# A change to a kernel

A Trainium2 kernel in Tile. Each change is traced through the code before it is run; then its result is given, and at the end why.

## The inputs

From the reference program:

~~~python
D_MODEL = 1024
BATCH = 1
SEQ = 1024
DEPTH = 1
DEC_BATCH = 8
DEC_SEQ = 4
PAST_LEN = 8192
PAGE_SIZE = 128
A_WIDTH = D_MODEL // 2
A_GROUPS = 4
A_GROUP_DIM = A_WIDTH // A_GROUPS
CHUNK = 128
B_HEADS = 8
HEAD_DIM = 64
B_WIDTH = B_HEADS * HEAD_DIM
KV_HEADS = 2
GQA = B_HEADS // KV_HEADS
BLOCK = 64
N_SELECT = 16
WINDOW = 512
CMP_HIDDEN = HEAD_DIM
N_KV_SLOTS = 6
N_PAGED_SLOTS = 4
QBLOCK = 128
D_FF = ((8 * D_MODEL // 3) + 127) // 128 * 128
CONV_W = 3
EPS = 1e-6
NEG = -1e30
FORCE_SCORE = 1e4
PAD_POS = -(2 ** 30)
KV_COLS = N_KV_SLOTS * KV_HEADS * HEAD_DIM
IN_COLS = 2 * A_WIDTH + B_WIDTH + KV_COLS + 3 * B_HEADS + 2 * D_MODEL
SPLIT_IDX = (2 * A_WIDTH, 2 * A_WIDTH + B_WIDTH, 2 * A_WIDTH + B_WIDTH + KV_COLS,
             2 * A_WIDTH + B_WIDTH + KV_COLS + 3 * B_HEADS)
kernel_name = "hybrid_gmlp_nsa_convffn_adaln_step"
~~~

The reference program's inputs, by name, type and shape:

~~~text
x_prompt: float32 [1, 1024, 1024]
x_sample: float32 [8, 4, 1024]
cache_kv: float32 [1, 640, 128, 4, 2, 64]
state_kv_win: float32 [1, 8, 512, 2, 2, 64]
state_ffn_conv: float32 [1, 8, 2, 5632]
page_table: int32 [8, 64]
c_prompt: float32 [1, 1024]
c_sample: float32 [8, 1024]
w_ada: float32 [1, 1024, 6144]
b_ada: float32 [1, 6144]
g_norm1: float32 [1, 1024]
w_in: float32 [1, 1024, 4376]
ln_v_g: float32 [1, 512]
ln_v_b: float32 [1, 512]
w_spatial: float32 [1, 4, 128, 128]
b_spatial: float32 [1, 4, 128]
cmp_pe: float32 [1, 2, 64, 64]
cmp_w1: float32 [1, 2, 64, 64, 64]
cmp_b1: float32 [1, 2, 64]
cmp_w2: float32 [1, 2, 64, 64]
cmp_b2: float32 [1, 2, 64]
w_branch_a: float32 [1, 512, 1024]
w_branch_b: float32 [1, 512, 1024]
w_out: float32 [1, 1024, 1024]
g_norm2: float32 [1, 1024]
w_up: float32 [1, 1024, 5632]
w_conv: float32 [1, 3, 5632]
b_conv: float32 [1, 5632]
w_down: float32 [1, 2816, 1024]
g_final: float32 [1024]
~~~

## The kernel

This version passes the check below. Parts that the changes do not touch are left out, as marked.

~~~python
from contextlib import ExitStack
import concourse.bass as bass
import concourse.tile as tile
from concourse import mybir
F32 = mybir.dt.float32
F32R = mybir.dt.float32r
BF = mybir.dt.bfloat16
I32 = mybir.dt.int32
AF = mybir.ActivationFunctionType
OP = mybir.AluOpType
AX = mybir.AxisListType
PSUM = bass.MemoryType.PSUM
R = 1056
# ... lines 14 to 19 stand in the diff
US = 2265
S2, S3 = 4, 2
EARLY = 8
TILES = (4, 5, 1, 6, 0, 7, 2, 3)
YP = (0, 1, 3, 5, 7), (2, 5)
VD = (0, 2, 4, 6, 8)
SCALE = {1: "dppd", 2: "ppddppdd"}
THIRD = (0, 1)
PAIRS = (0, 4, 1, 5, 2, 6, 3, 7) + tuple(range(8, 22))
class TP:
# ... lines 30 to 32 left out
    def __call__(self, shape, dt=F32, tag=None, bufs=None):
        TP.count += 1
        kw = {"name": f"t{TP.count}"}
        if tag is not None:
# ... lines 37 to 39 left out
    def release(self):
        self.pool.release()
def step_kernel(tc, A):
# ... lines 43 to 45 left out
    def mm(out, lhsT, rhs, start, stop, skip=False):
        m, n = lhsT.shape[-1], rhs.shape[-1] if len(rhs.shape) == 2 else rhs.shape[-1] * rhs.shape[-2]
        spent[0] += n * m * 4 / 128 if lhsT.dtype == F32 else n
        return pe.matmul(out, lhsT, rhs, start=start, stop=stop, skip_group_check=skip)
# ... lines 50 to 57 left out
    def new_pool(name, side=None):
        kw = {} if side is None else {"side": side}
        return TP(tc.alloc_tile_pool(name=name, bufs=1, reuse_waits="tile", **kw))
# ... lines 61 to 64 left out
    def pA():
        return psum([128, 512], F32, "A", 4)
    def pT():
        return psum([128, 512], F32, "T", 2)
    def pU():
# ... lines 70 to 74 left out
    C = new_pool("consts")
    C2 = new_pool("consts2", "right")
    S = new_pool("slots")
    NS = 24
    def slot(dt=F32):
        return S([128, R], dt, "S", NS)
    ident = C([128, 128])
    pool.memset(ident, 1.0)
    pool.affine_select(out=ident, in_=ident, pattern=[[-1, 128]], compare_op=OP.is_equal,
                       fill=0.0, base=0, channel_multiplier=1)
# ... lines 85 to 90 left out
    pool.affine_select(out=maskb[:, 0:128], in_=maskb[:, 0:128], pattern=[[1, 128]],
                       compare_op=OP.is_gt, fill=NEG, base=0, channel_multiplier=-1)
    pool.affine_select(out=maskb[:, 128:256], in_=maskb[:, 128:256], pattern=[[-1, 128]],
                       compare_op=OP.is_ge, fill=NEG, base=0, channel_multiplier=1)
    rep = C2([128, 128])
    pool.memset(rep, 0.0)
    for kk in range(-3, 4):
        pool.affine_select(out=rep, in_=rep, pattern=[[-1, 128]], compare_op=OP.not_equal,
                           fill=1.0, base=32 * kk, channel_multiplier=1)
# ... lines 100 to 105 left out
    pool.affine_select(out=cmp01, in_=cmp01, pattern=[[128, 8], [-64, 16]], compare_op=OP.is_ge,
                       fill=0.0, base=1 - 64, channel_multiplier=1)
    cmpadd = C2([128, 8, 16], BF)
    dve.tensor_scalar(cmpadd, cmp01, -1.0, -NEG, op0=OP.add, op1=OP.mult)
    tmpi = new_pool("ints", "right")
    pi = tmpi([128, 1], I32)
    pool.iota(pi, pattern=[[0, 1]], base=0, channel_multiplier=1)
    ci = tmpi([128, 128], I32)
    pool.iota(ci, pattern=[[1, 128]], base=0, channel_multiplier=0)
# ... lines 115 to 165 left out
    tmpi.release()
    W = new_pool("weights", "right")
    wq, RAWS = sync, 4
    R1 = new_pool("r1", "right")
    R0 = new_pool("r0")
    hblk = R1([32, 2, 64])
    pool.memset(hblk, 1.0)
    pool.affine_select(out=hblk, in_=hblk, pattern=[[-16, 2], [0, 64]], compare_op=OP.is_ge,
                       fill=0.0, base=0, channel_multiplier=1)
    pool.affine_select(out=hblk, in_=hblk, pattern=[[16, 2], [0, 64]], compare_op=OP.is_ge,
                       fill=0.0, base=15, channel_multiplier=-1)
    cT = R0([128, 8, 9])
    sync.dma_start(cT, A["cT"])
    X = R0([128, 8, R])
    xs = [X[:, k] for k in range(8)]
    def x_load(c):
        a, b = CH[c]
        for k in (0, 4):
            sync.dma_start(X[:, k:k + 4, a:b], A["xT"][k:k + 4, :, a:b].rearrange("k p r -> p k r"))
# ... lines 185 to 193 left out
    act.activation(th, cT, AF.Tanh, scale=0.5)
# ... lines 195 to 197 left out
    WP = 524
    def ada_load(ch, raw, per, queue):
        tiles = []
        for p0 in range(0, 8, per):
            t = raw()
            queue.dma_start(t, A["w_ada"][ch][:, p0 * 512:(p0 + per) * 512])
            tiles.append(t)
        return tiles
    def ada_chunk(ch, tiles, per, own, bank, bank2):
        ps = bank()
# ... lines 208 to 213 left out
        yield act.copy(modev, ps)
# ... lines 215 to 225 left out
    def row_sums(pv, ts):
        w = ts[0].shape[1]
        for i in range(-(-w // 128)):
            n = min(128, w - 128 * i)
            for k, t in enumerate(ts):
                m = mm(pv[0:n, i:i + 1], t[:, 128 * i:128 * i + n], ones, k == 0, k == len(ts) - 1)
        return m
    def rstd_rows(acc, a, b, pv=None):
        w = b - a
        m1 = None
        if pv is None:
            pv = pT()
# ... lines 238 to 247 left out
        pr = pU()
# ... lines 249 to 253 left out
    def newton_rsqrt(v, n):
# ... lines 255 to 260 left out
        roots.append(dve.scalar_tensor_tensor(y, t, 1.5, y, op0=OP.add, op1=OP.mult))
        return y
    def modulate(t, f, scale, shift, a, b, eng=dve):
        e = min(b, NP) - a
        act.activation(t[:, 0:e], t[:, 0:e], AF.Identity, scale=scale[:, f, 0:1], bias=shift[:, f, 0:1])
        if b > NP:
            ts = t[:, e:b - a].rearrange("p (b t) -> p b t", t=4)
            eng.tensor_tensor(ts, ts, scale[:, f, 1:9, None].to_broadcast([128, 8, 4]), op=OP.mult)
            eng.tensor_tensor(ts, ts, shift[:, f, 1:9, None].to_broadcast([128, 8, 4]), op=OP.add)
    def split(t, hi, lo):
        act.copy(hi, t)
        dve.tensor_tensor(lo, t, hi.bitcast(F32), op=OP.subtract)
    RB = R0([128, R])
    def x_stats(c):
# ... lines 275 to 280 left out
        pv = pT()
        row_sums(pv, sq[0:1])
        act.copy(RB[:, a:b], rstd_rows(None, a, b, pv)[0])
# ... lines 284 to 287 left out
    def wload(src, n):
        raw = W([128, WP], F32, "raw", RAWS)[:, 0:n]
        wq.dma_start(raw, src)
        hi = W([128, WP], F32R, "hi", 4)[:, 0:n]
        lo = W([128, WP], F32R, "lo", 4)[:, 0:n]
        split(raw, hi, lo)
        return hi, lo
    def rows_weights(ch):
        return [wload(A["w_rows"][ch][:, p0 * 262:(p0 + 2) * 262], 524) for p0 in range(0, 8, 2)]
    half = lambda: slot()[:, 0:1024]
# ... lines 298 to 300 left out
    for n, ch in enumerate((0, 2, 1, 3)):
        if n < 2:
            x_stats(n + 1)
        for _ in ada_chunk(ch, early[ch], 2, lambda: slot()[:, 0:512], pU, pT):
# ... lines 305 to 312 left out
    w1s = [slot() for _ in range(4)]
# ... lines 314 to 331 left out
    hh = [slot(F32R) for _ in range(8)]
    hl = [slot(F32R) for _ in range(8)]
    def h_tile(k, a, b):
        t = xs[k][:, a:b]
        e = min(b, NP) - a
        if k % 3 == 1:
            act.activation(t[:, 0:e], t[:, 0:e], AF.Identity, scale=A1[k // 4][:, k % 4, 0:1], bias=B1[:, k, 0:1])
        else:
            dve.tensor_scalar(t[:, 0:e], t[:, 0:e], A1[k // 4][:, k % 4, 0:1], B1[:, k, 0:1], op0=OP.mult, op1=OP.add)
        if b > NP:
            ts = t[:, e:b - a].rearrange("p (b t) -> p b t", t=4)
            dve.tensor_tensor(ts, ts, A1[k // 4][:, k % 4, 1:9, None].to_broadcast([128, 8, 4]), op=OP.mult)
            dve.tensor_tensor(ts, ts, B1[:, k, 1:9, None].to_broadcast([128, 8, 4]), op=OP.add)
        hi = act.copy(hh[k][:, a:b], t)
        return hi, (pool if k % 3 == 2 else dve).tensor_tensor(hl[k][:, a:b], t, hh[k][:, a:b].bitcast(F32),
                                                                 op=OP.subtract)
    def weights_t(src, K):
        hi, lo = [], []
        for p0 in range(0, K, 4):
            n = min(4, K - p0)
            a, b = wload(src[:, p0 * 128:(p0 + n) * 128], n * 128)
            for i in range(n):
                hi.append(a[:, i * 128:(i + 1) * 128])
                lo.append(b[:, i * 128:(i + 1) * 128])
        return hi, lo
    def products(w, xh, xl, a, b, evac, behind=(), bank=pA):
        ps = bank()[:, 0:b - a]
        K = len(xh)
        for k in reversed(range(K)):
            with ExitStack() as queue:
                for step, ins in behind:
                    if K - 1 - k >= step:
# ... lines 364 to 368 left out
    def dense(src, K, xh, xl, evac, load_weights=weights_t):
        w = load_weights(src, K)
        for a, b in CH:
            products(w, xh, xl, a, b, evac)
# ... lines 373 to 378 left out
    def rows(ch, steps=[(tt, k) for tt in range(9) for k in range(8)]):
        hi, lo = [], []
        for a, b in wr:
            for i in range(2):
                hi.append(a[:, i * 262:(i + 1) * 262])
                lo.append(b[:, i * 262:(i + 1) * 262])
        banks = {}
        for tt, k in steps:
            n = 128 if tt < 8 else 32
            c0 = tt * 128
            x0 = min(c0, R - 128)
            if k == 0:
                banks[tt] = pA()[:, 0:262]
            ps = banks[tt]
            mm(ps, hh[k][:, x0:x0 + 128], hi[k], k == 0, False)
            mm(ps, hh[k][:, x0:x0 + 128], lo[k], False, False)
            mm(ps, hl[k][:, x0:x0 + 128], hi[k], False, k == 7)
# ... lines 396 to 399 left out
            if ch < 2:
                if ch == 0 and tt in VD:
                    dve.tensor_copy(vn[tt][:, ch * 256:(ch + 1) * 256], ps[:, 0:256])
                else:
                    act.copy(vn[tt][:, ch * 256:(ch + 1) * 256], ps[:, 0:256])
# ... lines 405 to 408 left out
            act.copy(rk, ps[:, 0:256])
# ... lines 410 to 413 left out
                continue
            if tt < 8:
                v = rk.rearrange("p (s h e d) -> p s h e d", s=2, h=2, e=2)
                for be in range(2):
                    for dh in range(2):
# ... lines 419 to 425 stand in the diff
    def w1(d, s):
        return w1s[d // 8][:, (d % 8) * 128 + 64 * s:(d % 8) * 128 + 64 * s + 64]
    b1t = C2([128, 1])
    pages, starts, freed = ([], [], []), [], {}
    def load_pages(items, after=None, share=(1, 4, 6), depth=2):
        for n in range(0, len(items), 4):
# ... lines 432 to 440 left out
            with ExitStack() as order:
                if len(before) >= depth:
                    order.enter_context(tc.issue_after(before[-depth].ins))
                if own and after is not None:
                    order.enter_context(tc.issue_after(after.ins))
                rs = load()
            for (dst, src, _), r in zip(items[n:n + 4], rs):
                d = queue.dma_start(dst, src[bass.ds(r, 1)].rearrange("g p c -> p (g c)"))
            before.append(d)
            starts.append(d)
    hidden = []
# ... lines 452 to 459 stand in the diff
    def compress(n):
        if n not in paged:
            compress_load(n)
        st, home = paged.pop(n)
        ps = pU()
        for d in range(32):
            for s in range(2):
                m = mm(ps[64 * s:64 * s + 64, 0:128], w1(d, s),
                       st[:, :, s * 128 + 4 * d:s * 128 + 4 * d + 4], d == 0, d == 31)
            if d == 0 and hidden:
                compress_end(m)
        return n, ps, home
    def compress_act(n, ps, home):
        g = small(128, "pa", 3).rearrange("p (h c) -> p h c", h=2) if n == 15 else PG([128, 2, 64], F32, "g", 1)
        freed[home] = act.activation(g.rearrange("p h n -> p n h"), ps[:, 0:128].rearrange("p (n h) -> p n h", h=2),
                                     AF.Gelu_apprx_tanh, bias=b1t)
        hidden.append((n, g))
    def compress_end(m=None, bank=None):
# ... lines 478 to 480 left out
        pt = (bank or (pT if n >= 14 else pU))()
# ... lines 482 to 490 left out
    last = []
# ... lines 492 to 494 left out
    for c in range(3):
        with behind(last):
            for k in range(8):
                last = h_tile(k, *CH[c])
        rows(2, [(tt, k) for h in (range(4), range(4, 8)) for tt in range(3 * c, 3 * c + 3) for k in h])
    R0.release()
    PG = new_pool("pages")
    with behind(last):
# ... lines 503 to 505 left out
    first = compress(0)
# ... lines 507 to 510 left out
    ps = pU()
# ... lines 512 to 518 left out
    pt = pT()
# ... lines 520 to 523 left out
                          b2k[64 * h:64 * h + 64], None, op0=OP.add)
    pt = pT()
    mm(pt[0:32, 0:64], gp[64:128], w2[64:128, 1], True, True)
    vt = R1([32, 64])
    dve.tensor_tensor(vt, pt[0:32, 0:64], b2v[0:32, 0], op=OP.add)
    for j in range(4):
# ... lines 530 to 535 stand in the diff
    vn = [RV([128, 512]) for _ in range(8)] + [RV([32, 512])]
    lng = after(RV2([128, 512], F32, "sg", 2))
    lnb = after(RV2([128, 512], F32, "sg", 2))
    sync.dma_start(lng, bass.AP(tensor=A["ln"].tensor, offset=A["ln"].offset, ap=[[0, 128], [1, 512]]))
    sync.dma_start(lnb, bass.AP(tensor=A["ln"].tensor, offset=A["ln"].offset + 512, ap=[[0, 128], [1, 512]]))
    wspf = after(RV2([128, 512]))
    wsp = wspf.rearrange("p (g t) -> p g t", g=4)
    sync.dma_start(wsp, A["wspT"])
    pool.affine_select(out=wsp, in_=wsp, pattern=[[0, 4], [1, 128]], compare_op=OP.is_ge,
                       fill=0.0, base=0, channel_multiplier=-1)
    bspf = after(RV2([128, 512]))
    bsp = bspf.rearrange("p (g t) -> p g t", g=4)
    sync.dma_start(bsp, bass.AP(tensor=A["b_sp"].tensor, offset=A["b_sp"].offset,
                                ap=[[0, 128], [128, 4], [1, 128]]))
    wsp4 = RV2([32, 4, 4])
    for b in range(8):
        sync.dma_start(wsp4[4 * b:4 * b + 4], A["wspT"][0:4, :, 0:4])
    wsps = RV2([32, 4, 8, 4])
# ... lines 554 to 564 stand in the diff
        n = 128 if tt < 8 else 32
        st = RV2([128, 6], F32, "bn", 2)[0:n]
        dve.bn_stats(st, vn[tt])
        dve.bn_aggr(mv[0:n, tt], st)
    vv = C2([128, 9])
    dve.tensor_scalar(vv, mv[:, :, 1], EPS, None, op0=OP.add)
    y = newton_rsqrt(vv, 9)
    for tt in range(9):
        n = 128 if tt < 8 else 32
        dve.tensor_scalar(vn[tt], vn[tt], mv[0:n, tt, 0:1], y[0:n, tt:tt + 1],
                          op0=OP.subtract, op1=OP.mult)
        dve.tensor_tensor(vn[tt], vn[tt], lng[0:n], op=OP.mult)
        dve.tensor_tensor(vn[tt], vn[tt], lnb[0:n], op=OP.add)
    sync.dma_start(A["o_vch"], vn[8])
    act.activation(G[:, 0:8], G[:, 0:8], AF.Tanh, scale=0.5)
    act.activation(G[0:32, 8], G[0:32, 8], AF.Tanh, scale=0.5)
    dve.tensor_scalar(G[:, 0:8], G[:, 0:8], 0.5, 0.5, op0=OP.mult, op1=OP.add)
# ... lines 582 to 593 stand in the diff
        dense(A["w_t"][j], 8, hh, hl,
              lambda a, b, ps, u=u: act.activation(u[:, a:b], ps, AF.Gelu_apprx_tanh))
        for s in range(3):
            w = 512 if s < 2 else 32
            ps = pT()
            tmp = RV2([128, 512], F32, "sg", 2)
# ... lines 600 to 604 left out
                                  bsp[:, j, None, :].to_broadcast([128, 4, 128]), op=OP.add)
            else:
                mm(ps[:, 0:32], vn[8][:, 128 * j:128 * j + 128], wsps[:, j].rearrange("p b t -> p (b t)"), True, True)
                dve.tensor_tensor(tmp[:, 0:32].rearrange("p (b t) -> p b t", t=4),
                                  ps[:, 0:32].rearrange("p (b t) -> p b t", t=4),
# ... lines 610 to 642 stand in the diff
    YCW = C2([128, 2, 128])
    def small(w, tag, bufs):
        return C2([128, w], F32, tag, bufs)
    def blocks(gr, bank):
        pt = bank()
# ... lines 648 to 651 left out
        dve.tensor_reduce(GR[:, gr], gt, axis=AX.X, op=OP.add)
        g4 = small(4, "pg", 1)
        dve.tensor_scalar(g4, cg4, GR[:, gr, 1:2], None, op0=OP.mult)
        ps = bank()
        for i in range(4):
            b = 4 * gr + i
            mm(ps[32 * i:32 * i + 32, 0:128], QB[:, b].rearrange("p h t g -> p (h t g)"), kc_of(b), True, True)
        nm = small(1, "ps", 3)
        dve.tensor_reduce(nm, ps[:, 0:128], axis=AX.X, op=OP.max, negate=True)
# ... lines 661 to 667 left out
        yield US * 6
# ... lines 669 to 688 left out
        act.copy(pct, pt[:, 0:128])
        yield US * 8
# ... lines 691 to 697 left out
        for i in range(4):
            mm(po[32 * i:32 * i + 32, 0:128], pct[:, 32 * i:32 * i + 32], vc_of(4 * gr + i), True, True)
        oc = small(128, "pa", 3)
        dve.tensor_scalar(oc, po[:, 0:128], GR[:, gr, 0:1], None, op0=OP.mult)
        yield US * 2.5
# ... lines 703 to 727 stand in the diff
    KH, KL = [], []
    def key_tiles(j):
        k0, k1 = slot(F32R), slot(F32R)
        l0, l1 = slot(F32R), KX([128, NP], F32R) if j else slot(F32R)
        f = kr_of[j][:, 0:NP]
        for h, k, l in ((0, k0, l0), (1, k1, l1)):
            own, other = slice(64 * h, 64 * h + 64), slice(64 - 64 * h, 128 - 64 * h)
            act.copy(k[own, 0:NP], f[own])
            act.copy(k[other, 0:NP], f[own])
            dve.tensor_tensor(l[own, 0:NP], f[own], k[own, 0:NP].bitcast(F32), op=OP.subtract)
            dve.tensor_copy(l[other, 0:NP], l[own, 0:NP].bitcast(F32))
        KH.append((k0, k1))
        KL.append((l0, l1))
    def queries(i, l):
        c0 = 128 * i
        qs = slot(F32R)
        dve.tensor_copy(qs[0:1, 0:1], l[0:1, 0:1].bitcast(F32))
        for j in range(4):
            q = qt[j][:, c0:c0 + 128]
            for h in range(2):
                own, other = slice(64 * h, 64 * h + 64), slice(64 - 64 * h, 128 - 64 * h)
                c = (4 * h + j) * 128
                act.copy(qs[own, c:c + 128], q[own])
                dve.tensor_tensor(qs[other, c:c + 128], q[own], qs[own, c:c + 128].bitcast(F32), op=OP.subtract)
        return qs
    key_tiles(0)
    key_tiles(1)
    qt = [slot() for _ in range(4)]
    for j in range(4):
        sync.dma_start(qt[j], q_d[j])
    VV = [slot(), slot()]
# ... lines 759 to 768 stand in the diff
    R3S = new_pool("r3s")
    uses = []
    def page_buffer():
        n = len(uses)
        uses.append(None)
        assert n < 4 or uses[n - 4] is not None
        return n, R3S([128, 4, 4, 256], F32, f"st{n % 4}", 1), uses[n - 4] if n >= 4 else None
    YS = R3([128, 8, 32])
    near = {}
    def near_scores(gr):
        use, st, _ = page_buffer()
        st = st.rearrange("p a b c -> p (a b c)")
        wk = st[:, 0:2048].rearrange("p (b n) -> p b n", b=4)
        wv = st[:, 2048:4096].rearrange("p (b k c) -> p b k c", b=4, c=128)
# ... lines 783 to 785 left out
        ps = pM()
        for i in range(4):
            b = 4 * gr + i
            mm(ps[32 * i:32 * i + 32], QB[:, b].rearrange("p h t g -> p (h t g)"), wk[:, i], True, True)
        pt = pM()
        for i in range(4):
            mm(pt[32 * i:32 * i + 32, 0:32], QB[:, 4 * gr + i].rearrange("p h t g -> p (h t g)"), k_new[:, 1], True, True)
# ... lines 793 to 797 left out
        dve.tensor_reduce(nm, s, axis=AX.X, op=OP.max, negate=True)
# ... lines 799 to 803 left out
    def near_turn(gr):
# ... lines 805 to 809 left out
        act.copy(pst[:, 0:512], pt)
# ... lines 811 to 815 left out
    def near_values(gr):
# ... lines 817 to 824 left out
        uses[use] = act.copy(ow, po[:, 0:128])
        yield US * 2.5
# ... lines 827 to 830 left out
    def sel_scores(n):
        b, u = n // 4, n % 4
        if u == 0:
            sel_state[b] = (R3([128, 4], F32, "nm4", 2), R3([128, 4], F32, "s4", 2), [])
        nm4, s4, outs = sel_state[b]
        qb = QB[:, b].rearrange("p h t g -> p (h t g)")
        use, st, after = page_buffer()
        load_pages([(st[:, c, k], A["psel"], b * 64 + 16 * c + 4 * u + k) for c in range(4) for k in range(4)],
# ... lines 839 to 841 left out
        if u == 0:
            w = 544
            pt = pM()
            for c in range(4):
                mm(pt[32 * c:32 * c + 32, 0:32], qb, k_new[:, 0], True, True)
            dve.tensor_tensor(s[:, 512:544], pt[:, 0:32], new_sel[:, b], op=OP.add)
        ps = pM()
        for c in reversed(range(4)):
            mm(ps[32 * c:32 * c + 32], qb, st[:, c, :, 0:128], True, True)
        dve.tensor_tensor(s[:, 0:512].rearrange("p (n i) -> p n i", i=64), ps.rearrange("p (n i) -> p n i", i=64),
                          MB[:, b, 8 * u:8 * u + 8, None].to_broadcast([128, 8, 64]), op=OP.add)
        dve.tensor_reduce(nm4[:, u:u + 1], s[:, 0:w], axis=AX.X, op=OP.max, negate=True)
        act.activation(s[:, 0:w], s[:, 0:w], AF.Exp, bias=nm4[:, u:u + 1], accum_out=s4[:, u:u + 1])
        return use, st, s
# ... lines 856 to 867 left out
    def sel_values(n, use, st, pst):
        b, u = n // 4, n % 4
        po = pM()
        for k in range(4):
            for c in range(4):
                mm(po[32 * c:32 * c + 32, 0:128], pst[:, 128 * k + 32 * c:128 * k + 32 * c + 32],
                   st[:, c, k, 128:256], k == 0, k == 3 and not (u == 0 and c == 0))
# ... lines 875 to 877 left out
        uses[use] = act.copy(o, po[:, 0:128])
        sel_state[b][2].append(o)
    def sel_merge(b):
        nm4, s4, outs = sel_state[b]
        nl = R3([128, 1], F32, "sm1", 8)
        dve.tensor_reduce(nl, nm4, axis=AX.X, op=OP.min)
        n4 = R3([128, 4], F32, "sm4", 4)
        dve.tensor_scalar(n4, cg4, nl, None, op0=OP.mult)
        yield US * 3
# ... lines 887 to 889 left out
        dve.tensor_reduce(nM, pt[:, 0:4], axis=AX.X, op=OP.min)
        f = R3([128, 4], F32, "sm4", 4)
        act.activation(f, nm4, AF.Exp, scale=-1.0, bias=nM)
        sf = R3([128, 4], F32, "sm4", 4)
        dve.tensor_tensor(sf, s4, f, op=OP.mult)
        su = R3([128, 1], F32, "sm1", 8)
        dve.tensor_reduce(su, sf, axis=AX.X, op=OP.add)
        yield US * 4.5
# ... lines 898 to 906 left out
        yield US * 5
# ... lines 908 to 910 left out
    ada_next = iter(range(4, 12))
    def ada_late():
        ch = next(ada_next)
        use, st, _ = page_buffer()
        st = st.rearrange("p a b c -> p (a b c)")
        for p0 in (0, 2048):
            sync.dma_start(st[:, p0:p0 + 2048], A["w_ada"][ch][:, p0:p0 + 2048])
        part = ada_chunk(ch, [st], 8, lambda: R3([128, 544], F32, "su", 2)[:, 0:512], pM, pM)
        uses[use] = next(part)
# ... lines 920 to 924 left out
    def qtile(i):
        tile_of[i] = [q_first if i == TILES[0] else queries(i, KL[1][0]), None]
        yield US * 0
        c0 = 128 * i
        ps = pM()
# ... lines 930 to 935 left out
        dve.tensor_reduce(m, s, axis=AX.X, op=OP.max)
        dve.tensor_tensor(s, s, m[:, :, None].to_broadcast([128, 8, 16]), op=OP.subtract)
# ... lines 938 to 940 left out
        dve.tensor_reduce(z, s, axis=AX.X, op=OP.add)
# ... lines 942 to 946 left out
        yield US * 7
# ... lines 948 to 950 left out
        act.copy(ct, pt[:, 0:128])
# ... lines 952 to 954 left out
    def span_of(i, branch):
        first = max(0, i - 4) if branch else 0
        return first, i + 1 - first
    def scores(n, branch, heads):
        i, j = units[n]
        qs = tile_of[i][0]
        m4, s4, probs = state[n]
        first, nk = span_of(i, branch)
        ps = pD()
        L = 128 * nk
        w = L if len(heads) == 2 else L // 2
        for c in range(2):
            h = heads[c % len(heads)]
            hd = 4 * h + j
            k0 = 128 * first + (0 if len(heads) == 2 else c * w)
            last = len(heads) == 2 or c == 1
            edge = branch == 1 and i >= 4 and c == 0
            o = ps[:, c, 0:w]
            mm(o, qs[:, hd * 128:hd * 128 + 128], KH[branch][h][:, k0:k0 + w], True, False)
            mm(o, qs[:, hd * 128:hd * 128 + 128], KL[branch][h][:, k0:k0 + w], False, not (last or edge))
            if last:
# ... lines 976 to 978 left out
        P = slot()
        if len(heads) == 2:
            dve.tensor_reduce(m4[:, branch], ps[:, :, 0:w], axis=AX.X, op=OP.max, negate=True)
            for h in heads:
                act.activation(P[:, 512 * h:512 * h + w], ps[:, h, 0:w], AF.Exp,
                               bias=m4[:, branch, h:h + 1], accum_out=s4[:, branch, h:h + 1])
                probs[branch, h] = P[:, 512 * h:512 * h + w]
        else:
            h, = heads
            dve.tensor_reduce(m4[:, branch, h:h + 1], ps[:, :, 0:w], axis=AX.XY, op=OP.max, negate=True)
            act.activation(P[:, 0:L].rearrange("p (a c) -> p a c", a=2), ps[:, :, 0:w], AF.Exp,
                           bias=m4[:, branch, h:h + 1], accum_out=s4[:, branch, h:h + 1])
            probs[branch, h] = P[:, 0:L]
    def attend(n):
        if n >= len(units):
            return []
        i, _ = units[n]
        state[n] = R3([128, 2, 2], F32, "m4", 4), R3([128, 2, 2], F32, "s4a", 4), {}
        return [lambda b=b, hs=hs: scores(n, b, hs) for b in range(2) for hs in (((0,), (1,)) if i >= 4 else ((0, 1),))]
    def turn(n):
        if not 0 <= n < len(units):
            return []
        i, _ = units[n]
        probs = state[n][2]
        def group(parts):
# ... lines 1004 to 1010 left out
            for branch, h, k, w in parts:
                (act.copy if w > 2 else dve.tensor_copy)(probs[branch, h][:, 128 * k:128 * (k + w)], pt[:, c:c + 128 * w])
                c += 128 * w
        groups, rest = [], []
        for branch in range(2):
            nk = span_of(i, branch)[1]
            for k in range(0, nk, 4):
                w = min(4, nk - k)
                for h in range(2):
                    if w < 3:
                        rest.append((branch, h, k, w))
                    else:
                        groups.append([(branch, h, k, w)])
        while rest:
            take = []
            while rest and sum(p[3] for p in take) + rest[0][3] <= 4:
                take.append(rest.pop(0))
            groups.append(take)
        return [lambda g=g: group(g) for g in groups]
    def norm(n):
        i, j = units[n]
        s4 = state[n][1]
        dve.reciprocal(s4, s4)
        dve.tensor_tensor(s4, s4, G[:, i, 8:24].rearrange("p (b h g) -> p b h g", b=2, h=2)[:, :, :, j], op=OP.mult)
        f = R3([128, 256], F32, "f4", 1)
        pool.tensor_copy(f.rearrange("p (b h d) -> p b h d", b=2, h=2), s4[:, :, :, None].to_broadcast([128, 2, 2, 64]))
        state[n] += f,
    def values(n):
        i, j = units[n]
        _, _, probs, f = state.pop(n)
# ... lines 1041 to 1044 left out
        act.copy(fs, pf[:, 0:256])
        mm(po[:, 0:128], vcb[:, j], tile_of[i][1], True, True)
        for branch in range(2):
            first, nk = span_of(i, branch)
            for k in range(nk):
                for h in range(2):
                    mm(po[64 * h:64 * h + 64, 128 + 128 * branch:256 + 128 * branch], v_of(first + k, branch, h),
# ... lines 1052 to 1057 left out
    def later(steps, wait):
        pending.append([spent[0] + wait, steps])
    def advance(p):
        wait = next(p[1], None)
        if wait is None:
# ... lines 1063 to 1069 left out
    def deal():
        nonlocal m
        one_more()
        if begin is not None and m < 33 and spent[0] >= max(begin + m * every, turned_at[0] + US * 1.2 if m else 0):
            m += 1
            sel_step(m - 1)
    def hurry():
        advance(min(pending, key=lambda p: p[0]))
    held, turned, turned_at = {}, {}, [0]
    def sel_step(m):
        if m:
            while m - 1 not in turned:
                hurry()
            use, st, _ = held.pop(m - 1)
            sel_values(m - 1, use, st, turned.pop(m - 1))
            if m % 4 == 0:
                later(sel_merge(m // 4 - 1), US * 2.5)
        if m < 32:
            held[m] = sel_scores(m)
            turned_at[0] = float("inf")
            def turning():
                turned[m] = sel_turn(m, held[m][2])
                turned_at[0] = spent[0]
                yield from ()
            later(turning(), US * 3)
    UNIT, SEL = 1504, 6400
    every = UNIT * sum(i + 2 + min(i + 1, 5) for i, _ in units[2:]) // 32 + SEL
    begin, m = None, 0
    ya, ah, al = [], [], []
    def ya_load():
        for i in (0, 2):
            use, st, _ = page_buffer()
            st = st.rearrange("p a b c -> p (a b c)")[:, 0:2 * R].rearrange("p (j r) -> p j r", r=R)
            sync.dma_start(st, ya_d[i:i + 2].rearrange("j p r -> p j r"))
            ya.extend([st[:, 0], st[:, 1]])
            uses[use] = ()
        use, st, _ = page_buffer()
        st = st.rearrange("p a b c -> p (a b c)").rearrange("p (m c) -> p m c", c=512)
        sync.dma_start(st, A["w_ba"].rearrange("m p c -> p m c"))
        return st
    def ya_split(j):
        a, l = slot(F32R), slot(F32R)
        split(ya[j], a, l)
        ah.append(a)
        al.append(l)
    def near_turning(gr):
        near_turn(gr)
        yield from ()
    def step(n):
        nonlocal begin, wba
        ds, gs = attend(n), turn(n - 1)
        if n % 4 == 2 and n + 2 < len(units):
            later(qtile(units[n + 2][0]), 0)
        if ds:
            deal()
            ds.pop(0)()
        deal()
        if n >= 2:
            while tile_of[units[n - 2][0]][1] is None:
                hurry()
            values(n - 2)
        if gs:
            norm(n - 1)
        if n == 2:
            begin = spent[0]
        if n in (2, 6):
            near_scores(n // 4)
            later(near_turning(n // 4), US * 4.5)
        if n in (3, 7):
            later(near_values(n // 4), 0)
            one_more()
        rounds = max((len(gs) + 1) // 2, len(ds), 1)
        if n % 4 == 1 and n < 32:
            later(ada_late(), US * 2.5)
        if n >= len(units):
            for j in range(4)[2 * (n - len(units)):2 * (n - len(units)) + 2]:
                ya_split(j)
        for r in range(rounds):
            for _ in range(2):
                deal()
                if gs:
                    gs.pop(0)()
            deal()
            if ds:
                ds.pop(0)()
        if n == 0:
            while hidden:
                hurry()
            later(blocks(1, pM), 0)
        if n == len(units) - 1:
            wba = ya_load()
# ... lines 1161 to 1208 left out
    W = new_pool("weights3", "right")
# ... lines 1210 to 1213 left out
    def weights(src, K, late=lambda t: t):
        w = [], []
        for k in range(0, K, 4):
            hi, lo = parts(raw_load(src[:, 128 * k:128 * min(k + 4, K)], late))
# ... lines 1218 to 1220 left out
    def parts(x):
        n = x.shape[1]
        hi, lo = (W([128, 512], F32R, tag, 4)[:, 0:n] for tag in ("hi", "lo"))
# ... lines 1224 to 1239 left out
        def evac(a, b, ps, t=t, m=m):
# ... lines 1241 to 1301 left out
    T2, T3, T1 = ([R5([128, R], F32R) for _ in range(4)] for _ in range(3))
# ... lines 1303 to 1308 left out
    copied = []
    def half_products(w, x, banks, behind=(), start=True):
        steps = list(behind)
        for c in range(2):
            with ExitStack() as queue:
# ... lines 1314 to 1316 left out
                for k in range(4):
                    hi, lo = (x[k][:, HR * i + HB * c:HR * i + HB * c + HB] for i in range(2))
# ... lines 1319 to 1345 left out
    def first_products(j, behind=()):
        t = slot()
        X = [pA(), pA()]
# ... lines 1349 to 1354 left out
    def pair_weights(j):
        a11, a12, a21, a22 = (raw_load(A["w_up"][n][:, c:c + 512]) for n in (j, 22 + j) for c in (0, 512))
# ... lines 1357 to 1360 left out
        s1, s2, s3, s4 = t0[:, 0:512], t0[:, 512:1024], t1[:, 0:512], t1[:, 512:1024]
# ... lines 1362 to 1370 left out
    def pair(j, cst, raws, sums, add_up, begun=None):
        (a11, a12, a22), (s1, s2, s3, s4) = raws, sums
# ... lines 1373 to 1376 left out
        def product(w, x, X, start=True):
            half_products(parts(w), x, X, (), start)
        def add(up, half, banks, other):
            for o, c, c0, n in pieces(up, half):
                dve.tensor_tensor(o, by4(banks[c][:, c0:c0 + n], n), other(c, c0, n), op=OP.add)
# ... lines 1382 to 1385 left out
        S, Z = [pT(), pT()], [pU(), pU()]
        if begun is None:
            X = [pA(), pA()]
# ... lines 1389 to 1406 left out
        else:
# ... lines 1408 to 1415 left out
            else:
                S, Z = Z, S
# ... lines 1418 to 1421 left out
            if j == 0:
                Z = [pT(), pT()]
                product(s1, T1, Z)
            add(ug, 1, Z, u3)
            X = [pA(), pA()]
# ... lines 1427 to 1435 left out
        sa, sg = (t[:, 1026:1026 + 48].rearrange("p (b t) -> p b t", t=6)[:, :, 0:4] for t in (a, g))
# ... lines 1437 to 1445 left out
    T4, B22, F = [], [], []
# ... lines 1447 to 1450 left out
    def sums_of(k):
        h2_tile(k, *done)
        h2_tile(4 + k, *done)
        f = slot()
        F.append((f[:, 0:HR], f[:, HR:R]))
        dve.tensor_tensor(F[k][0], b2(4 + k), b2(k), op=OP.subtract)
        dve.tensor_tensor(F[k][1], F[k][0], b1(k), op=OP.add)
        turned(F[k][1], T2[k])
# ... lines 1459 to 1492 left out
    def ff_pair(c):
        (a, b), k0 = CH[c], len(ff[c])
        w = b - a
        for k in (k0, k0 + 1):
            home = (0 if k < 6 else 1, 2 if k < 6 else 0 if k < 16 else 1, 0 if k < 6 else 1 if k < 16 else 2)[c]
            t = R6([128, 768], F32R, "ff", 16) if home == 1 else R6B([128, 768], F32R, "ff", 6) if home else slot(F32R)
            hi, lo = t[:, 0:w], t[:, 384:384 + w]
# ... lines 1500 to 1504 left out
    def down(m, f, ps, k0, k1, behind=()):
# ... lines 1506 to 1593 left out
def layouts(np, i):
# ... lines 1595 to 1605 left out
    def stat(a):
        K, M = a.shape
# ... lines 1608 to 1669 left out
~~~

## The check

Each version is built for the chip and then run in the instruction-level simulator with its race detector on. The run must end, and the outputs must be finite and agree with the reference within bounds. A version can fail by a data race, a semaphore race, a deadlock, NaN or inf, wrong values, a read of memory that it has not written, or a refusal by the build. The simulator fills memory that was never written with NaN and refuses most reads of bytes that still belong to an earlier tile. Tile gives a tile its slot at its first write; tiles of one tag take their slots in the order in which the code first writes them, while other ready work may be reordered; a deadlock over slots is found when the kernel is built. The race detector takes semaphore waits and drains, with what follows from them, as order. Queue order serves between TensorE's matmuls and transposes, except in the row-tile case below; on another engine it does not order a compute instruction's write after an earlier compute instruction's read, whatever the distance. It also counts as data races, when nothing orders them, two engines on one PSUM bank and 32-partition quadrant, reads included; two matmuls from different row tiles of one tiling mode into one bank and quadrant; and two Pool instructions in which different Q7 cores both read or both write the same 16 partitions, the cores being counted from each operand's start partition. A wait on an engine's compute instruction covers its earlier compute instructions. Most reads of SBUF or PSUM bytes last written under another tensor's name are refused, padding included.

## Change 1, to the kernel above

~~~diff
--- before.py
+++ after.py
@@ -14,6 +14,7 @@
 NP = 1024
 CH = ((0, 384), (384, 768), (768, 1056))
 HR, HB = 528, 264
+HQ = 304
 EPS = 1e-6
 NEG = -1e30
 AHEAD = 2
@@ -419,7 +420,6 @@
                         (dve if dh else pool).tensor_copy(
                             xb[64 * dh:64 * dh + 64, :, :, 2 * tt + be, :].rearrange("p d s h -> p s h d"),
                             v[64 * be:64 * be + 64, :, :, dh, :])
-    LATE = 9
     KC, VC = slot(), slot()
     kc_of = lambda b: KC[:, b * 128:(b + 1) * 128]
     vc_of = lambda b: VC[:, b * 128:(b + 1) * 128]
@@ -452,8 +452,8 @@
     paged = {}
     def compress_load(n):
         b, half = n // 2, n % 2
-        home = "b" if n >= LATE and n % 2 else "a"
-        st = (R2B if home == "b" else PG)([128, 32, 256], F32, "st", 1)
+        home = "a"
+        st = PG([128, 32, 256], F32, "st", 1)
         load_pages([(st[:, i], A["pcmp"], b * 64 + half * 32 + i) for i in range(32)], freed.get(home),
                    () if n == 5 else (1, 4, 6))
         paged[n] = st, home
@@ -530,6 +530,7 @@
         dve.tensor_tensor(vcb[32 * j:32 * j + 32, j].rearrange("p (h d) -> p h d", h=2),
                           vt[:, None, :].to_broadcast([32, 2, 64]), hblk, op=OP.mult)
     compress_act(*first)
+    compress_load(1)
     R1.release()
     RV = new_pool("rv", "right")
     RV2 = new_pool("rv2", "right")
@@ -554,11 +555,15 @@
     for g in range(4):
         dve.tensor_tensor(wsps[:, g], wsp4[:, g, None, :].to_broadcast([32, 8, 4]),
                           tri32[0:32].rearrange("p (b t) -> p b t", t=4), op=OP.mult)
+    def step(n):
+        compress_act(*compress(n))
+        if n < 15:
+            compress_load(n + 1)
     rows(0)
     wr = rows_weights(1)
-    compress_act(*compress(1))
+    step(1)
     rows(1)
-    compress_act(*compress(2))
+    step(2)
     mv = RV2([128, 9, 2])
     dve.memset(mv, 1.0)
     for tt in range(9):
@@ -582,12 +587,6 @@
     dve.tensor_scalar(G[0:32, 8], G[0:32, 8], 0.5, 0.5, op0=OP.mult, op1=OP.add)
     sig_d = dram([16, 128, R])
     stored = []
-    def merge_gate(j, sg):
-        dense(A["w_t"][10 + j], 8, hh, hl,
-              lambda a, b, ps, sg=sg: act.activation(sg[:, a:b], ps, AF.Tanh, scale=0.5))
-        dve.tensor_scalar(sg, sg, 0.5, 0.5, op0=OP.mult, op1=OP.add)
-        stored.append(pool.dma_start(sig_d[j], sg))
-        return sg
     ya_d = dram([4, 128, R])
     for j in range(4):
         u = slot()
@@ -610,33 +609,18 @@
                                   bsp[:, j, None, 0:4].to_broadcast([128, 8, 4]), op=OP.add)
             uc = u[:, 512 * s:512 * s + w]
             pool.tensor_tensor(uc, uc, tmp[:, 0:w], op=OP.mult)
-        sync.dma_start(ya_d[j], u)
+        pool.dma_start(ya_d[j], u)
         if j % 2:
-            compress_act(*compress(3 + j // 2))
+            step(3 + j // 2)
     RV2.release()
     RV.release()
+    W.release()
+    W = new_pool("weights2", "right")
+    TR = new_pool("tr", "right")
     q_d = dram([4, 128, R])
     QB = C2([128, 8, 2, 4, 4])
     dve.memset(QB, 0.0)
     k_new = C2([128, 2, 32])
-    def query(j):
-        q = slot()
-        dense(A["w_t"][4 + j], 8, hh, hl,
-              lambda a, b, ps, t=q: act.mul(t[:, a:b], ps, 0.125))
-        for h in range(2):
-            dve.tensor_copy(QB[64 * h:64 * h + 64, :, h, :, j],
-                            q[64 * h:64 * h + 64, NP:R].rearrange("p (b t) -> p b t", t=4))
-        pool.dma_start(q_d[j], q)
-    kr_of = []
-    def key(j):
-        kr = slot()
-        kr_of.append(kr)
-        dense(A["w_t"][8 + j], 8, hh, hl, lambda a, b, ps, t=kr: act.copy(t[:, a:b], ps))
-        dve.tensor_copy(k_new[:, j], kr[:, NP:R])
-        pool.dma_start(A["o_k"][j], kr)
-        if j == 1:
-            for b in range(8):
-                pool.dma_start(A["o_wsk"][b][:, 508:512], kr[:, NP + 4 * b:NP + 4 * b + 4])
     GR = C2([128, 2, 3])
     GS = C2([128, 8])
     MB = C2([128, 8, 32])
@@ -703,25 +687,142 @@
         pt = bank()
         mm(pt[:, 0:128], oc, ident, True, True)
         dve.tensor_copy(YCW[:, gr], pt[:, 0:128])
-    first_blocks = blocks(0, pT)
-    fill = [lambda j=j: query(j) for j in range(4)] + [lambda j=j: merge_gate(j, slot()) for j in range(16)]
-    fill += [lambda j=j: key(j) for j in range(2)]
-    fill = iter(fill)
-    R2B = new_pool("r2b")
+    first_blocks = blocks(0, pU)
+    quarter = lambda ts, k0, c: [tuple(t[:, c:c + HQ] for t in (hh[k], hl[k])) for k in range(k0, k0 + 4)]
+    B11, B12, B21, B22 = quarter(hh, 0, 0), quarter(hh, 0, HQ), quarter(hh, 4, 0), quarter(hh, 4, HQ)
+    T2, T3, T4 = ([(TR([128, HQ], F32R), TR([128, HQ], F32R)) for _ in range(4)] for _ in range(3))
+    f32 = lambda x: (x[0].bitcast(F32), x[1].bitcast(F32))
+    homes = [0]
+    def out_tile():
+        homes[0] += 1
+        return TR([128, R], F32, "o", 1) if homes[0] % 3 == 0 else slot()
+    def sum_tile(i):
+        return TR([128, 512], F32, f"sum{i}", 1)
+    def parts_into(x, hi, lo):
+        act.copy(hi, x)
+        dve.tensor_tensor(lo, x, hi.bitcast(F32), op=OP.subtract)
+    def sums_of(k):
+        (h11, l11), (h12, l12), (h21, l21), (h22, l22) = (f32(x[k]) for x in (B11, B12, B21, B22))
+        t = TR([128, R], F32, "o", 1) if k % 2 else slot()
+        f0, f1, d = (t[:, HQ * i:HQ * i + HQ] for i in range(3))
+        e = sum_tile(k % 2)[:, 0:HQ]
+        pool.tensor_tensor(d, l22, l12, op=OP.subtract)
+        dve.tensor_tensor(f0, h22, h12, op=OP.subtract)
+        dve.tensor_tensor(f0, f0, d, op=OP.add)
+        dve.tensor_tensor(f1, f0, h11, op=OP.add)
+        dve.tensor_tensor(f1, f1, l11, op=OP.add)
+        parts_into(f1, *T2[k])
+        pool.tensor_tensor(e, h21, f1, op=OP.subtract)
+        pool.tensor_tensor(e, e, l21, op=OP.add)
+        parts_into(f0, *T3[k])
+        parts_into(e, *T4[k])
+    def last_sums():
+        t = slot()
+        for k in range(4):
+            (h11, l11), (h12, l12) = (f32(x[k]) for x in (B11, B12))
+            g, d = (t[:, c:c + HQ] for c in ((0, HQ), (HQ, 2 * HQ))[k % 2][0:1] + (2 * HQ,))
+            pool.tensor_tensor(d, l12, l11, op=OP.subtract)
+            dve.tensor_tensor(g, h12, h11, op=OP.subtract)
+            dve.tensor_tensor(g, g, d, op=OP.add)
+            parts_into(g, *B12[k])
+    def weight_parts(x):
+        hi, lo = (W([128, 512], F32R, tag, 3) for tag in ("hi", "lo"))
+        split(x, hi, lo)
+        return [[t[:, c:c + 128] for c in range(0, 512, 128)] for t in (hi, lo)]
+    def quarter_products(w, x, ps, first, last):
+        for k in range(4):
+            hi, lo = x[k]
+            mm(ps, w[0][k], hi, first and k == 0, False, not (first and last))
+            mm(ps, w[0][k], lo, False, False, not (first and last))
+            mm(ps, w[1][k], hi, False, last and k == 3, not (first and last))
+    rest = [tuple(t[:, 2 * HQ:R] for t in (hh[k], hl[k])) for k in range(8)]
+    def pair(m, n, ev):
+        raws = []
+        for j, c in ((m, 0), (m, 512), (n, 0), (n, 512)):
+            raws.append(W([128, 512], F32, "raw", 4))
+            act.dma_start(raws[-1], A["w_t"][j][:, c:c + 512])
+        a11, a12, a21, a22 = raws
+        g, t = out_tile(), out_tile()
+        first, second, third = slice(0, HQ), slice(HQ, 2 * HQ), slice(2 * HQ, R)
+        plain = [pA()[:, 0:R - 2 * HQ] for _ in range(2)]
+        X, S, Z = pA()[:, 0:HQ], pT()[:, 0:HQ], pT()[:, 0:HQ]
+        add = lambda o, x, y: dve.tensor_tensor(o, x, y, op=OP.add)
+        s1, s2 = sum_tile(0), sum_tile(1)
+        w = weight_parts(a11)
+        quarter_products(w, rest[0:4], plain[0], True, False)
+        quarter_products(w, B11, X, True, True)
+        act.copy(g[:, first], X)
+        w = weight_parts(a12)
+        quarter_products(w, rest[4:8], plain[0], False, True)
+        quarter_products(w, B21, X, False, True)
+        ev(t[:, third], plain[0])
+        ev(t[:, first], X)
+        yield
+        pool.tensor_tensor(s1, a21, a22, op=OP.add)
+        pool.tensor_tensor(s2, s1, a11, op=OP.subtract)
+        quarter_products(weight_parts(a21), rest[0:4], plain[1], True, False)
+        s3, s4 = a21, a12
+        pool.tensor_tensor(s3, a11, a21, op=OP.subtract)
+        pool.tensor_tensor(s4, a12, s2, op=OP.subtract)
+        quarter_products(weight_parts(s2), T2, S, True, True)
+        add(t[:, second], S, g[:, first])
+        quarter_products(weight_parts(s3), T3, S, False, True)
+        add(g[:, second], S, g[:, first])
+        quarter_products(weight_parts(s1), B12, Z, True, True)
+        add(g[:, second], Z, g[:, second])
+        w = weight_parts(a22)
+        quarter_products(w, T4, S, False, True)
+        add(g[:, first], S, g[:, first])
+        ev(g[:, 0:2 * HQ], g[:, 0:2 * HQ])
+        quarter_products(w, rest[4:8], plain[1], False, True)
+        ev(g[:, third], plain[1])
+        quarter_products(weight_parts(s4), B22, Z, False, True)
+        add(t[:, second], Z, t[:, second])
+        ev(t[:, second], t[:, second])
+        yield t, g
+    def gate(o, x):
+        act.activation(o, x, AF.Tanh, scale=0.5)
+    def scaled(o, x):
+        act.mul(o, x, 0.125)
+    def copied(o, x):
+        if o is not x:
+            act.copy(o, x)
+    def query(j, q):
+        for h in range(2):
+            dve.tensor_copy(QB[64 * h:64 * h + 64, :, h, :, j],
+                            q[64 * h:64 * h + 64, NP:R].rearrange("p (b t) -> p b t", t=4))
+        pool.dma_start(q_d[j], q)
+    def merge_gate(j, sg):
+        dve.tensor_scalar(sg, sg, 0.5, 0.5, op0=OP.mult, op1=OP.add)
+        stored.append(pool.dma_start(sig_d[j], sg))
+    kr_of = []
+    def key(j, kr):
+        kr_of.append(kr)
+        dve.tensor_copy(k_new[:, j], kr[:, NP:R])
+        pool.dma_start(A["o_k"][j], kr)
+        if j == 1:
+            for b in range(8):
+                pool.dma_start(A["o_wsk"][b][:, 508:512], kr[:, NP + 4 * b:NP + 4 * b + 4])
     n = 5
-    for k in range(1, 20):
-        next(fill)()
-        if k in (12, 14, 16, 18):
+    for i in range(11):
+        j = 2 * i
+        m, fn, ev, base = ((4 + j, query, scaled, 4) if i < 2 else (6 + j, merge_gate, gate, 10) if i < 10 else
+                           (8, key, lambda o, x: act.copy(o, x), 8))
+        work = pair(m, m + 1, ev)
+        next(work)
+        if i == 0:
+            for k in range(4):
+                sums_of(k)
+            last_sums()
+        step(n)
+        n += 1
+        for x, j in zip(next(work), (m - base, m + 1 - base)):
+            fn(j, x)
+        if i in (5, 6, 7, 8):
             next(first_blocks, None)
-        if k in (2, 4, 6, 9, 11, 13, 15, 17, 19):
-            compress_act(*compress(n))
-            n += 1
-    for n in (14, 15):
-        compress_load(n)
-    for f in fill:
-        f()
     for b in range(8):
         pool.dma_start(A["o_wsv"][b][508:512], vs_new[4 * b:4 * b + 4, 128:256])
+    TR.release()
     W.release()
     KX = new_pool("kx", "right")
     R3 = new_pool("r3", "right")
@@ -759,10 +860,7 @@
     for i in range(2):
         sync.dma_start(VV[i][:, 0:1024].rearrange("p (k c) -> p k c", c=256),
                        A["o_rows"][1][512 * i:512 * i + 512].rearrange("(k p) c -> p k c", p=128))
-    compress_act(*compress(14))
     q_first = queries(TILES[0], KL[0][0])
-    compress_act(*compress(15))
-    R2B.release()
     PG.release()
     psum.release()
     psum = psum_pool(1)
~~~

### Trace

1. The hunks in order.
 - `HQ = 304` is added and `LATE` removed.
 - `compress_load` always uses `PG` tag "st" (bufs 1), home "a".
 - `compress_load(1)` moves to just after `compress_act(*first)`.
 - A new `step(n)` compresses n, then loads n+1. It serves n = 1, 2, 3, 4 in place of the bare calls.
 - The old dense `merge_gate`, `query` and `key` go. The `ya_d` store moves from the sync queue to the Pool queue.
 - `W` is released and reopened as "weights2", with `TR` above it on the right side. `R2B` is gone.
 - `blocks(0, ...)` takes `pU` instead of `pT`.
 - New sum tiles T2, T3, T4, `out_tile`, `sums_of`, `last_sums`, `quarter_products` and the generator `pair` use tag "S", TR tags "o", "sum0", "sum1", three pA banks and two pT banks.
 - A loop of 11 pairs runs, with `step(5)` to `step(15)` inside. `TR.release()` follows, and the late `compress(14)` and `compress(15)` calls are removed.

2. Compression count. The printed calls are 0, then 1, 2, 3, 4, then n = 5 + i for i = 0..10, which is 5..15. All 16 are compressed once. Each `step(n)` with n < 15 loads n+1, and `compress` pops it from `paged`. The tile "st" has one slot. The load of n+1 is written after the matmuls of `compress(n)`, and `freed["a"]` is that n's activation, so nothing here waits on a later instruction. Closed by `if n < 15`.

3. Is the algebra right? `f0` = B22−B12 (T3), `f1` = f0+B11 (T2), `e` = B21−T2 (negated T4), and `last_sums` turns B12 into B12−B11. Weight sums: s1 = a21+a22, s2 = s1−a11, s3 = a11−a21, s4 = a12−s2.
 - g[first] starts as P1 = a11·B11. X then gains a12·B21, so t[first] = C11.
 - S = s2·T2, so t[second] = P1+P6. S += s3·T3, so g[second] = P1+P6+P7, and adding Z = s1·T1 gives C22.
 - S += a22·e, and with g[first] = P1 this gives C21. Z += s4·B22, added to t[second], gives C12.
 All four quadrants match the seven-product form. The rows of m and n come out as `t` and `g`, which is what `yield t, g` and the zip expect.

4. Shapes. 2·HQ = 608 and R−608 = 448, so every PSUM output (304 or 448 fp32) fits the 512 of one bank. `quarter` reads columns 0:304 and 304:608, and `rest` reads 608:1056. Overwriting B12 touches neither `rest` nor B11.

5. Accumulation flags. X, S and Z begin with `first` true, and later products use start False. The Trainium skill's PSUM page says the stop flag has no observable effect on the bits and that a start clears its own bank only. `plain[0]`, `plain[1]`, X, S and Z are five separate bank tiles, so the open groups do not clear each other. In-place s3 over a21 comes after the split of a21, and s4 over a12 after its split. No fault here.

6. Space. TR holds 3·4·2·1216 = 29184 bytes, plus 4224 for "o" and 2·2048 for the sums: 37504. The new W is (4+3+3)·2048 = 20480. Together 57984. Removed: the old W, 12·2096 = 25152, and R2B's 32·256·4 = 32768, together 57920. The growth is 64 bytes without padding. With each 2096-byte tile rounded up to 2112 the old sum is 58112, above the new one. The release order TR, then W, respects the right-hand stack.

7. Slots of tag "S". `slot()` draws from `NS = 24`. At the start of the pair loop these are live:
 - `hh`: 8, read by B11, B21, B22 and `rest` in every pair.
 - `hl`: 8, likewise.
 - `w1s`: 4, read by `w1(d, s)` in every compression up to `compress(15)`.
 - `KC, VC = slot(), slot()`: 2, read later through `kc_of` and `vc_of` in `blocks`. The writing lines of `compress_end` are left out, but the result of n = 0 leaves through it during `compress(1)`, at `if d == 0 and hidden`.
 That is 22, with 2 free. The `u` tiles have ended by their last store.

8. First trip, i = 0. `next(work)` runs `pair(4, 5, scaled)` to its first yield. `g, t = out_tile(), out_tile()` sets homes to 1 and 2. Neither is divisible by 3, so both are `slot()`. Before the yield, `act.copy(g[:, first], X)` writes g (slot 23), and `ev(t[:, third], plain[0])` and `ev(t[:, first], X)` write t (slot 24). Now 24 of 24 are taken.

9. Next comes `sums_of(0)`: `t = TR([128, R], F32, "o", 1) if k % 2 else slot()`. For k = 0 this is `slot()`, a 25th tile, first written by `pool.tensor_tensor(d, l22, l12, ...)`. Which of the 24 can be given back before that write?
 - g is still needed by `add(t[:, second], S, g[:, first])`, written after the yield.
 - t is still needed by `ev(t[:, second], ...)` and then by the query copies and store.
 - S there comes from `quarter_products(weight_parts(s2), T2, S, True, True)`, which reads T2[0].
 - T2[0] is written by `parts_into(f1, *T2[k])`, and f1 lies in that same 25th tile.
 So the tile waits for g or t, g and t wait for S, S waits for T2[0], and T2[0] waits for the tile.

10. Could another order break the cycle? Tiles of one tag are first written in code order, so g and t come before the sum tile. `hh` and `hl` cannot end early, since T3, the `rest` products and the later pairs read them. `w1s` lasts to n = 15. `KC` and `VC` keep accumulated columns. `sums_of(2)` and `last_sums` ask for a slot in the same state. Nothing opens the cycle.

11. Last trip, i = 10. homes become 21 and 22. 21 % 3 = 0, so g is the TR tile "o", and `key(1, g)` puts it in `kr_of[1]`. `key_tiles(1)` reads it after `TR.release()`. This is a second suspect: a read of a tile whose pool has been released. The printed lines do not show whether that is refused or only ordered.

12. pU banks. `blocks(0, pU)` now shares with `compress`. Whether a bank is held over a yield lies in omitted lines.

13. Weighing. The 25th slot in pair 0 is needed on every schedule, and the cycle through T2[0] has no exit. The late read of `kr_of[1]` comes afterwards in the code and its effect is uncertain. The forecast is that the build finds a deadlock over the slots of tag "S".

Verdict before the run: it deadlocks (chance of passing: 6 in 100).

### Result

The version deadlocked.

~~~text
DeadlockException: Deadlock detected!
Tile t3161_23560 (needed by I-23561, InstMemset from kernel.py::242) is waiting for a slot of tag 'rs' of pool 'consts' (bufs=3); all of that tag's slots are held by t2073_15827, t2142_16212, t2219_16621.
Tile t460_3959 (needed by I-3960, InstDMACopy from kernel.py::743) is waiting for a slot of tag 'raw' of pool 'weights2' (bufs=4); all of that tag's slots are held by t418_3497, t419_3499, t420_3501, t421_3503.
Tile t435_3573 (needed by I-3575, InstTensorTensor from kernel.py::709) is waiting for a slot of tag 'S' of pool 'slots' (bufs=24); all of that tag's slots are held by t143_546, t144_547, t145_548, t146_549, t154_573, t155_574, t156_575, t157_576, t158_577, t159_578, t160_579, t161_580, t162_581, t163_582, t164_583, t165_584, t166_585, t167_586, t168_587, t169_588, t172_592, t173_593, t422_3505, t423_3506.
Tile t653_6027 (needed by I-6037, InstDMACopy from kernel.py::448) is waiting for a slot of tag 'st' of pool 'pages' (bufs=1); all of that tag's slots are held by t612_5627.
If the tiles on a line above must be live at the same time, raise bufs= for their tag or give some of them another tag.
  line 1753, in kernel: with tile.TileContext(nc, schedule_with_timeline_sim=True) as tc:
~~~

## Trying a fix

Steps 7 to 9 found it: tag 'S' of pool 'slots' (bufs=24) is full with t422_3505 and t423_3506 as pair 0's outputs, while t435_3573 is `sums_of(0)`'s tile. `last_sums` repeats the slip. The `kr_of[1]` home in TR, suspected in step 11, is mended too.

~~~diff
--- before.py
+++ after.py
@@ -696,5 +696,5 @@
     def out_tile():
         homes[0] += 1
-        return TR([128, R], F32, "o", 1) if homes[0] % 3 == 0 else slot()
+        return TR([128, R], F32, "o", 1) if homes[0] % 3 == 0 and homes[0] < 21 else slot()
     def sum_tile(i):
         return TR([128, 512], F32, f"sum{i}", 1)
@@ -704,5 +704,5 @@
     def sums_of(k):
         (h11, l11), (h12, l12), (h21, l21), (h22, l22) = (f32(x[k]) for x in (B11, B12, B21, B22))
-        t = TR([128, R], F32, "o", 1) if k % 2 else slot()
+        t = TR([128, R], F32, "o", 1)
         f0, f1, d = (t[:, HQ * i:HQ * i + HQ] for i in range(3))
         e = sum_tile(k % 2)[:, 0:HQ]
@@ -718,5 +718,5 @@
         parts_into(e, *T4[k])
     def last_sums():
-        t = slot()
+        t = TR([128, R], F32, "o", 1)
         for k in range(4):
             (h11, l11), (h12, l12) = (f32(x[k]) for x in (B11, B12))
~~~

The five scratch tiles pass through TR tag "o" one after another, before pair 1 first writes its `g` there, and none needs a pair output. Tag "S" then peaks at 22 + 2 = 24. The last pair's two outputs wait only for pair 9's stores, and survive `TR.release()`. No bytes are added. The remaining risk is a second fault in `blocks(0, pU)`, whose lines are partly left out, or in the space; both look likely to hold. Chance of passing: 72 in 100.

The patched version passed the check.

The pass confirms that moving the scratch of `sums_of` and `last_sums` opens the cycle; the patched version was not run on a chip. The need of the `homes[0] < 21` hunk is unproven. The patch cures the fault. It gives up the overlap of neighbouring `sums_of` calls, which now share one buffer. A TR tag of their own would also open the cycle, if the space holds 4224 more bytes; that was not tried.

## Why change 1 failed

A slot returns only after its tile's last access, and the tiles of one tag are first written in code order. Both come from the stated behaviour of Tile, so the build deadlocks when no holder can reach its last access without the waiter's result, directly or through later work. In straight code, one holder that can end without it, and whose last access is not queued behind it, is enough to let in a waiter that is the next tile of its tag. Before the change, each `query`, `key` and `merge_gate` took one `slot()` for its output and no scratch, and that output needed no later tile of the tag.

On a chip. The build stops while the instructions are being ordered, so no program exists and nothing reaches a chip.

The trace in hindsight. The forecast was right. Steps 7 to 9 decided it, and they hold. Step 7 leaned on left-out lines for how `KC` and `VC` are filled, and said so; the holders in the message bear its count out. Step 11 stays open: the patched version keeps both key outputs in tag "S", so its run does not show whether the late read of `kr_of[1]` would be refused. On step 12, the patched version passed with `blocks(0, pU)` unchanged, so that is no fault for this check.

To carry over. When a change adds scratch tiles to a tag that long-lived tiles nearly fill, count the live tiles at the scratch's first write, outputs already begun included. If none is free, check that at least one holder can reach its last access without the scratch's result.
